# A change to a kernel

A Trainium2 kernel in raw Bass. Each change is traced through the code before it is run; then its result is given, and at the end why.

## The inputs

From the reference program:

~~~python
D_MODEL = 1024
BATCH = 1
SEQ = 256
DEPTH = 2
MEM_LEN = 256
N_BRANCHES = 4
MIX_WIDTH = D_MODEL // N_BRANCHES
HEAD_DIM = 64
MIX_HEADS = MIX_WIDTH // HEAD_DIM
NSA_CMP_LEN = 32
NSA_CMP_STRIDE = 16
NSA_SLC_LEN = 64
NSA_TOP_N = 8
NSA_WINDOW = 512
Q_BLOCK = 128
FORCE_BONUS = 1e4
N_BUCKETS = 32
MAX_DISTANCE = 128
RET_CHUNK = 128
ROPE_BASE = 10000.0
RET_NORM_EPS = 1e-5
RWKV_DECAY_LORA = 32
RWKV_AAA_LORA = 32
RWKV_GATE_LORA = 64
RWKV_GN_EPS = 64e-5
RWKV_SIZES = (MIX_WIDTH, MIX_WIDTH, MIX_WIDTH, RWKV_DECAY_LORA, RWKV_AAA_LORA, RWKV_GATE_LORA)
RWKV_COLS = sum(RWKV_SIZES)
CONV_WIDTH = 3
XA_HEADS = 4
XA_HEAD_DIM = D_MODEL // XA_HEADS
D_FF = 4 * D_MODEL
IN_SIZES = (MIX_WIDTH, 6 * HEAD_DIM, 3 * MIX_HEADS, 4 * MIX_WIDTH, RWKV_COLS, 3 * MIX_WIDTH, N_BRANCHES * D_MODEL)
IN_COLS = sum(IN_SIZES)
RMS_EPS = 1e-6
NEG_INF = -1e30
DEPTH_2 = 1
D_MIX = D_MODEL
SB_HEAD_DIM = 64
D_SB = D_MIX // 2
SB_HEADS = D_SB // SB_HEAD_DIM
BLOCK_Q = 128
LRU_BLOCKS = 4
def setup_inputs(seed=0):
    out = dict(first_inputs(seed))
    for name, value in second_inputs(seed + 1).items():
        if name != "x":
            out[name + "_2"] = value
    return out
def setup_inputs(seed=0):
    import zlib
    import numpy as np
    out = dict(_drawn_inputs(seed))
    spreads = {}
    factors = {'nsa_cmp_pe': 4.692,
     'ret_norm_g': 5.121,
     'rwkv_w2': 3.081,
     'rwkv_a0': 2.768,
     'rwkv_k_k': 5.525,
     'rwkv_k_a': 4.495,
     'rwkv_ln_g': 5.468,
     'rwkv_ln_b': 5.367,
     'ln_xa_pre': 2.763,
     'ln_xa_post': 2.814,
     'ln_mlp_pre': 2.766,
     'ln_mlp_post': 2.922,
     'q_norm_g_2': 8.0,
     'k_norm_g_2': 6.375,
     'lru_conv_b_2': 6.573,
     'lru_wa_2': 2.692,
     'lru_ba_2': 22.869,
     'lru_bx_2': 8.0,
     'conf_dw_b_2': 5.305,
     'conf_ln_g_2': 4.628,
     'conf_ln_b_2': 64.0,
     'conf_pw_b_2': 6.47,
     'norm2_g_2': 4.125}
    for name, (base, spread) in spreads.items():
        noise = np.random.default_rng([zlib.crc32(name.encode()), seed]).standard_normal(out[name].shape)
        drawn = base * np.exp(spread * noise) if base else spread * noise
        out[name] = jnp.asarray(drawn.astype(out[name].dtype))
    for name, factor in factors.items():
        out[name] = (out[name] * factor).astype(out[name].dtype)
    return out
~~~

## The kernel

This version passes the check below. Parts that the changes do not touch are left out, as marked.

~~~python
import collections
import itertools
import math
from contextlib import ExitStack
import numpy as np
import concourse.bass as bass
from concourse import mybir
F32 = mybir.dt.float32
FR = mybir.dt.float32r
ALU = mybir.AluOpType
ACT = mybir.ActivationFunctionType
AX = mybir.AxisListType
MUL, ADD, SUB, MAX = ALU.mult, ALU.add, ALU.subtract, ALU.max
RING = 4
UNIT = 2048
ARENA = 17632
NEG = -1e30
LOOK = 2
MORE = 2
KEYS = 2
CAP = 64
class Cols:
    def __init__(self, items):
        self.at, self.n = {}, 0
# ... lines 25 to 36 left out
PAR2_COLS = Cols([("qg", 1), ("kg", 1), ("cw", 8), ("cb", 2),
                   ("wa", 256), ("wx", 256), ("ba", 2), ("bx", 2), ("lam", 2), ("db", 2),
                   ("lng", 2), ("lnb", 2), ("pw", 512), ("pb", 2), ("og", 8), ("rt", 288)])
# ... lines 40 to 63 left out
    put("iota", np.tile(np.arange(CAP, dtype=np.float32), (128, 1)))
# ... lines 65 to 67 left out
    half = 32
# ... lines 69 to 98 left out
    kc, vc, ks, vs, kw, vw = [list(range(256 + 64 * i, 320 + 64 * i)) for i in range(6)]
# ... lines 100 to 112 left out
    big, wide, half = [(8, 256)] * 2, [(4, 512)] * 2, [(2, 1024)] * 2
    out = []
    for _ in range(2):
# ... lines 116 to 126 left out
        self.sem, self.n = sem, 0
        self.way, self.at = "both", {"both": {}, "few": {}, "many": {}}
    def __call__(self, *name):
        self.n += 1
        self.at[self.way][name] = self.n
        return 1
    def mark(self, *name):
        self.at[self.way][name] = self.n
# ... lines 135 to 138 left out
    def then_inc(self, sem, n):
        return self
# ... lines 141 to 143 left out
    def wait_ge(self, sem, value):
        if value > self.seen.get(sem.name, 0):
            self.seen[sem.name] = value
            if self.e is not None:
                self.e.wait_ge(sem, value)
    def matmul(self, o, a, b, start, stop, skip_group_check=False):
        return Nothing() if self.e is None else self.e.matmul(o, a, b, start=start, stop=stop,
                                                              skip_group_check=skip_group_check)
    def transpose(self, o, a, ident):
        return Nothing() if self.e is None else self.e.transpose(o, a, ident)
    def activation(self, o, a, f, bias=0.0, scale=1.0, accum_out=None):
# ... lines 155 to 158 left out
        return self.e.activation(o, a, f, bias=bias, scale=scale, accum_out=accum_out)
    def tensor_tensor(self, o, a, b, op):
        return Nothing() if self.e is None else self.e.tensor_tensor(o, a, b, op)
# ... lines 162 to 168 left out
        return Nothing() if self.e is None else self.e.scalar_tensor_tensor(out=o, in0=a, scalar=s, in1=b,
                                                                            op0=op0, op1=op1)
# ... lines 171 to 180 left out
    def dma_start(self, o, a):
        return Nothing() if self.e is None else self.e.dma_start(o, a)
class Banks:
    def __init__(self):
        self.now = {"turn": list(range(8)), "had": {}}
# ... lines 186 to 190 left out
    def keep(self, name):
        b, before = self.take(name)
# ... lines 193 to 198 left out
class Layer:
    pass
def build(nc, W, CW, CS, CO, PR, PR2, GB, x_in, mem_in, out, scratch, bias_d, gate_d):
    ctx = ExitStack()
# ... lines 203 to 213 stand in the diff
        gn = sb("gn", 1024)
        with nc.sbuf_tensor("arena", [128, ARENA], F32) as arena:
            pass
        rounded = sb("rounded", ARENA, FR)
        psum = ctx.enter_context(nc.psum_tensor("psum", [128, 8, 512], F32))
        def sem(name):
# ... lines 220 to 226 stand in the diff
        s_gain, s_post, s_mem, s_par2, s_out = (sem(n) for n in ("gain_in", "post_in", "mem_in", "par2_in", "out_done"))
        P, A, V, G = Count(s_pe), Count(s_act), Count(s_dve), Count(s_pool)
        engines = (P, A, V, G)
        banks = collections.defaultdict(int)
        freed = {}
        def C(name):
            o, n = SHAPE_COLS.at[name]
            return cst[:, o:o + n]
# ... lines 235 to 246 left out
        Xv = X[:, :].rearrange("p (t d) -> p t d", t=2)
# ... lines 248 to 251 left out
        def half(b, q=None):
            v = psum[:, b, :].rearrange("p (q n) -> p q n", q=2)
            return v if q is None else v[:, q, :]
        def heads4(b):
            return psum[:, b, :].rearrange("p (h n) -> p h n", h=4)
        def flat(ap):
            return ap.rearrange("p a b -> p (a b)")
        def again(ap, c):
            return flat(ap)[:, 512 * c:512 * c + 512].rearrange("p (h n) -> p h n", h=4)
        ar = {"n": 0, "top": ARENA}
        def al(*dims, of=arena):
            n = int(np.prod(dims))
            o = ar["n"]
            ar["n"] += n
            assert ar["n"] <= ar["top"], (ar["n"], ar["top"])
            v = of[:, o:o + n]
            if len(dims) == 2:
                v = v.rearrange("p (a b) -> p a b", a=dims[0])
            if len(dims) == 3:
                v = v.rearrange("p (a b c) -> p a b c", a=dims[0], b=dims[1])
            return v
# ... lines 273 to 279 left out
        for l in range(2):
# ... lines 281 to 287 left out
            lower = ar["n"]
# ... lines 289 to 314 left out
            beside = ar["n"]
# ... lines 316 to 363 left out
        b2.st = [[al(2, 384) for _ in range(2)] for _ in range(3)]
        b2.rec = [al(2, 256) for _ in range(5)] + [al(2, 8), al(4)]
        b2.cnf = [al(2, 256), al(2, 256), al(1, 256)]
        b2.q = [b2.rec[3], b2.rec[4]]
# ... lines 368 to 394 stand in the diff
        n_units = len(units)
        u_moe = n_units - 192
        u_taps = u_moe - 8
        n_ring = u_moe + LOOK
        def slot_of(u):
            if u < n_ring + RING:
                return u % RING, u - RING
            if u < n_ring + RING + MORE:
                return RING + u - n_ring - RING, None
# ... lines 404 to 437 stand in the diff
                    of, n = freed[before]
                    pe.wait_ge(of.sem, n)
                banks[name] = b
                return b
            def mm(o, pairs, start=True, stop=True, skip=False):
                n = len(pairs)
                for i, (a, b) in enumerate(pairs):
                    ins = pe.matmul(o, a, b, start and i == 0, stop and i == n - 1, skip)
                return ins
# ... lines 447 to 453 left out
            def unit():
# ... lines 455 to 461 stand in the diff
                n = wh.shape[2] // 128
# ... lines 463 to 468 left out
            def proj_rows(rhs, *name):
                u, wh, wl = unit()
# ... lines 471 to 478 left out
            def norm(xn, *name):
                for t in range(2):
                    for j in range(2):
                        b = bank(*name, t, j)
                        pe.wait_ge(s_dve, V[(*name, "xn", t)])
# ... lines 484 to 487 left out
            def tok_out(lhs, *name, between=None):
# ... lines 489 to 491 left out
                for q in range(4):
                    u, wh, wl = unit()
# ... lines 494 to 502 left out
            def stats(src, *name):
                b = bank(*name)
                mm(psum[:, b, :], [(C("bones"), flat(src))]).then_inc(s_pe, P(*name))
# ... lines 506 to 521 left out
            for l in range(2):
# ... lines 523 to 792 left out
                acc = {(t, j): bank("mlpout", l, t, j, keep=True) for t in range(2) for j in range(2)}
# ... lines 794 to 796 left out
                def down(g):
                    for j in range(2):
                        u, wh, wl = unit()
                        pe.wait_ge(s_dve, V["hh", g, 2, l])
                        for t in range(2):
                            ts = slice(128 * t, 128 * t + 128)
                            ins = mm3(psum[:, acc[t, j], :], [((hh[g % 2][0][:, k, ts], hh[g % 2][1][:, k, ts]),
                                                              (wh[:, k, :], wl[:, k, :])) for k in range(4)],
                                      start=g == 0, stop=g == 7)
                            ins.then_inc(s_pe, P("mlpout", l, t, j))
                        P.mark("unit", u)
                    P.mark("down", g, l)
# ... lines 809 to 854 left out
            def group_norm(i, n, sqa):
                b = bank("gn", i)
                pe.wait_ge(s_dve, V["gnsq", i])
                mm(psum[:, b, 0:256], [(C("ones"), sqa[:, j, :]) for j in range(n)]).then_inc(s_pe, P("gn", i))
# ... lines 859 to 869 stand in the diff
                        ins = mm(half(banks["cu",], j), [(w[:, i, :], b2.zu[:, j, k:k + 256])], start=k == 0, stop=k == 30)
                ins.then_inc(s_pe, P("cu"))
                P.mark("unit", u)
            cu, ct1, _ = b2.cnf
# ... lines 874 to 933 left out
            pe.wait_ge(s_dve, V["n2"])
# ... lines 935 to 938 left out
            pe.wait_ge(s_dve, V["gw"])
            mm(psum[:, b, 0:32], [(C("s_lt_t"), mo.mk[:, 0, :])])
# ... lines 941 to 1024 stand in the diff
                def expert_in(e):
                    for nm in ("dg", "du"):
                        two = [unit() for _ in range(2)]
# ... lines 1028 to 1037 left out
                def expert_out(e):
                    for j in range(2):
                        u, wh, wl = unit()
# ... lines 1041 to 1050 left out
                for e in range(32):
                    if e < 31:
                        expert_in(e + 1)
# ... lines 1054 to 1062 stand in the diff
            def gone(*name):
                freed[name] = (A, A.n)
# ... lines 1065 to 1081 stand in the diff
                    act(n.rs[:, 2 + t:3 + t], n.rs[:, t:t + 1], ACT.Sqrt, *name, "rt", t, bias=C("eps6"), scale=1.0 / 1024)
            def norm_cut(dst, *name):
# ... lines 1084 to 1088 left out
            def post_add(name, l, rs, tmp):
                for j in range(2):
                    for t in range(2):
                        ac.wait_ge(s_pe, P[name, l, t, j])
                        act(tmp[:, 0:512], psum[:, banks[name, l, t, j], :], ACT.Square, name, "sq", t, j, l,
                            acc=rs[:, 2 * t + j:2 * t + j + 1])
# ... lines 1095 to 1101 left out
            ac.dma_start(par[:, :], PR).then_inc(s_par, 16)
            ac.dma_start(Xv, x_in.rearrange("b (t p) d -> p (b t) d", t=2)).then_inc(s_x, 16)
# ... lines 1104 to 1497 left out
            ac.wait_ge(s_dve, V["n2", "xn", 1])
# ... lines 1499 to 1506 left out
            def store(*name):
                ac.wait_ge(s_dve, V[name])
# ... lines 1509 to 1575 stand in the diff
                    for i in (0, 2):
# ... lines 1577 to 1592 left out
                    unit()
# ... lines 1594 to 1608 stand in the diff
                ve.tensor_copy(o, a).then_inc(s_dve, V(*name))
# ... lines 1610 to 1621 left out
            def gone(*name):
                freed[name] = (V, V.n)
            def lower(dst, src, *name):
                tt(dst[1], src, dst[0].bitcast(F32), SUB, *name)
# ... lines 1626 to 1640 stand in the diff
                    rec(n.rs[:, 2 + t:3 + t], n.rs[:, 2 + t:3 + t])
                    ve.wait_ge(s_gain, 16 * (gain_of["".join(map(str, name))] + 1))
                    stt(n.xn[:, t, :], src[:, t, :], n.rs[:, 2 + t:3 + t], gn[:, :], MUL, MUL, *name, "xn", t)
            def norm_cut(dst, *name, full=None):
                for t in range(2):
                    for j in range(2):
                        sl = (slice(None), slice(4 * j, 4 * j + 4), slice(128 * t, 128 * t + 128))
                        pv = heads4(banks[(*name, t, j)])
                        ve.wait_ge(s_act, A[(*name, "hi", t, j)])
# ... lines 1650 to 1653 left out
            def post_add(name, l, gb, n, rs, tmp):
# ... lines 1655 to 1659 left out
                for t in range(2):
                    for j in range(2):
                        js = slice(512 * j, 512 * j + 512)
# ... lines 1663 to 1665 left out
            def wide(ap, n):
# ... lines 1667 to 1671 left out
            for l in range(2):
# ... lines 1673 to 1675 left out
                if l == 0:
                    for h in range(4):
                        ve.wait_ge(s_pe, P["bias", h])
# ... lines 1679 to 2148 left out
            for t in range(2):
                for j in range(2):
                    js = slice(512 * j, 512 * j + 512)
# ... lines 2152 to 2160 left out
            lg, oh, l3, gw, oh1, mk_, posm = mo.lg, mo.oh, mo.l3, mo.gw, mo.oh1, mo.mk, mo.posm
# ... lines 2162 to 2192 left out
            ts(mo.flag, mo.flg[:, 0:1], CAP + 0.5, None, ALU.is_gt, None, "flag")
            tt(posm, psum[:, b, 0:64].rearrange("p (t n) -> p t n", t=2), mk_, MUL)
            tt(posm, posm, mk_, ADD)
# ... lines 2196 to 2252 stand in the diff
                    for i in (0, 2):
                        unit()
                        ve.wait_ge(s_act, A["dg", e, i])
                        stt(sg[:, i:i + 2, :], sg[:, i:i + 2, :], 1.0, half(banks["dg", e, i]), ADD, MUL)
# ... lines 2257 to 2264 left out
                def expert_out(e):
                    for j in range(2):
                        unit()
                        for t in range(2):
                            xs = Xv[:, t, 512 * j:512 * j + 512]
# ... lines 2270 to 2278 left out
        def pool(gp, branch):
            def gain(name):
                i = gain_of[name]
                gp.dma_start(gn[:, 0:1024], GB[rows[i]:rows[i] + 1, :].broadcast_to([128, 1024])).then_inc(s_gain, 16)
            def post(dst, i):
                gp.dma_start(dst[:, 0:1024], GB[i:i + 1, :].broadcast_to([128, 1024])).then_inc(s_post, 16)
            def gates(l):
                for n in range(16):
# ... lines 2287 to 2291 left out
                    gp.dma_start(gate_d[:, 512 * g:512 * g + 512], flat(layers[l].stg[n % 2])).then_inc(s_gate[n % 2], 16)
# ... lines 2293 to 2301 left out
            for l in range(2):
# ... lines 2303 to 2312 left out
                gp.dma_start(flat(L.cw), CW[l]).then_inc(s_cmp, 16)
# ... lines 2314 to 2320 left out
                gp.memset(flat(L.aPz), 0.0).then_inc(s_pool, G("aPz"))
                gp.memset(flat(L.rPz), 0.0).then_inc(s_pool, G("aPz0", l))
# ... lines 2323 to 2328 left out
                for m in range(4):
                    gp.dma_start(flat(L.Gt[:, 8 * m:8 * m + 8, :]), gate_d[:, 2048 * m:2048 * m + 2048]).then_inc(s_gin[m], 16)
                gp.dma_start(L.mem, mem_in.rearrange("b (t p) d -> p (b t) d", t=2)).then_inc(s_mem, 16)
                for m in BRANCHES[1:3]:
                    for jj in range(4):
                        js = slice(2 * jj, 2 * jj + 2)
                        gp.wait_ge(s_dve, V["merge", m, jj, l])
                        gp.wait_ge(s_pool, G.n)
                        gp.tensor_tensor(L.mg[:, js, :], L.mg[:, js, :], L.mt[:, js, :], ADD).then_inc(s_pool, G("sum", m, jj, l))
                gp.wait_ge(s_dve, V["mem", l, "xn", 1])
                gain(f"xa{l}")
                post(L.gb, 7 * l)
                gp.wait_ge(s_dve, V["xa", l, "xn", 1])
# ... lines 2342 to 2344 left out
                gp.wait_ge(s_dve, V["mlp", l, "xn", 1])
                gain("mix1" if l == 0 else "n1")
                gp.wait_ge(s_pe, P["mlp start", l])
                gp.wait_ge(s_act, A["mlp", l, "hi", 1, 1])
                gp.wait_ge(s_dve, V["mlp", l])
                if l:
                    gp.dma_start(par2, PR2).then_inc(s_par2, 16)
                post(L.gb2, 7 * l + 2)
# ... lines 2353 to 2370 stand in the diff
            branch(gp, (G,), few, many, ())
# ... lines 2372 to 2385 stand in the diff
            for u in range(1, n_ring + RING + MORE):
                if u == n_ring + RING:
                    sp.wait_ge(s_pe, P["b2 end"])
                    sp.wait_ge(s_act, A["ynorm", 0])
                    sp.wait_ge(s_dve, V["b2 end"])
# ... lines 2391 to 2423 left out
        for _ in range(2):
# ... lines 2425 to 2430 left out
        def _(eng):
            sync(Seq(eng), fork)
        @block.gpsimd
        def _(eng):
            pool(Seq(eng), fork)
        @block.scalar
        def _(eng):
            scalar(Seq(eng), fork)
        @block.tensor
        def _(eng):
            tensor(Seq(eng), fork)
        @block.vector
        def _(eng):
# ... lines 2444 to 2482 left out
    put("og", tiles(i["out_norm_g_2"][0], 8))
# ... lines 2484 to 2487 left out
    plan, parts = pieces(), []
# ... lines 2489 to 2560 left out
~~~

## The check

Each version is built for the chip and then run in the instruction-level simulator with its race detector on. The run must end, and the outputs must be finite and agree with the reference within bounds. A version can fail by a data race, a semaphore race, a deadlock, NaN or inf, wrong values, a read of memory that it has not written, or a refusal by the build. The simulator fills memory that was never written with NaN and refuses most reads of bytes that still belong to an earlier tile.

## Change 1, to the kernel above

~~~diff
--- before.py
+++ after.py
@@ -203,11 +203,15 @@
     with ctx:
         def sb(name, n, dt=F32):
             return ctx.enter_context(nc.sbuf_tensor(name, [128, n], dt))
-        ring = sb("ring", RING * UNIT)
+        with nc.sbuf_tensor("ring", [128, RING * UNIT], F32) as ring:
+            pass
+        ring_low = sb("ring_low", RING * UNIT, FR)
         cst = sb("cst", SHAPE_COLS.n)
         par = sb("par", PAR_COLS.n)
         X = sb("resid", 2048)
         hl = sb("hl", 3 * 4096, FR)
+        with nc.sbuf_tensor("ht_raw", [128, 4096], F32) as ht_raw:
+            pass
         ht = sb("ht", 4096, FR)
         ax = sb("ax", 4096, FR)
         hx = sb("hx", 1024, FR)
@@ -220,7 +224,7 @@
             return ctx.enter_context(nc.semaphore(name))
         s_pe, s_act, s_dve, s_pool = sem("tensor_done"), sem("scalar_done"), sem("vector_done"), sem("pool_done")
         s_const, s_par, s_x, s_once = sem("const_in"), sem("par_in"), sem("x_in"), sem("once_in")
-        s_w = [sem(f"weights_in{n}") for n in range(RING + MORE)]
+        s_w = [sem(f"weights_in{n}") for n in range(RING + 2 * MORE)]
         s_hank, s_bias, s_cmp, s_rope, s_decay = (sem(n) for n in ("hankel", "bias_in", "cmp_in", "rope_in", "decay_in"))
         s_gate = [sem(f"gate_out{n}") for n in range(2)]
         s_gin = [sem(f"gate_in{n}") for n in range(4)]
@@ -368,27 +372,35 @@
         b2.sq, b2.rb = b2.rec[1], b2.rec[2]
         ar["n"] = 0
         mo = Place()
-        slots = [ring[:, UNIT * n:UNIT * n + UNIT] for n in range(RING)] + [al(UNIT) for _ in range(MORE)]
+        slots = [ring[:, UNIT * n:UNIT * n + UNIT] for n in range(RING)]
+        lows = [ring_low[:, UNIT * n:UNIT * n + UNIT] for n in range(RING)]
+        for _ in range(MORE):
+            lows.append(rounded[:, ar["n"]:ar["n"] + UNIT])
+            slots.append(al(UNIT))
+        for n in range(MORE):
+            lows.append(ht[:, UNIT * n:UNIT * n + UNIT])
+            slots.append(ht_raw[:, UNIT * n:UNIT * n + UNIT])
         mo.dsg = arena[:, ar["n"]:ar["n"] + 1024].rearrange("p (k n) -> p k n", k=4)
         mo.XS = [al(2, 1024, of=rounded) for _ in range(2)]
-        third = rounded[:, ar["n"]:ar["n"] + 2048]
+        odd = [rounded[:, ar["n"]:ar["n"] + 2048]]
         mo.hf = al(8, 256)
-        out_of = rounded[:, ar["n"]:ar["n"] + 3072]
         mo.n2 = Place()
-        ye = al(3072)
-        mo.n2.xn, mo.n2.junk, mo.n2.rs = ye[:, 0:2048].rearrange("p (t d) -> p t d", t=2), ye[:, 2048:3072], al(8)
-        mo.YE = [tuple(out_of[:, 1024 * n + 512 * i:1024 * n + 512 * i + 512] for i in range(2)) for n in range(3)]
+        mo.YE = [rounded[:, ar["n"] + 1024 * i:ar["n"] + 1024 * i + 1024] for i in range(2)]
+        mo.n2.xn = al(2, 1024)
+        odd.append(rounded[:, ar["n"]:ar["n"] + 2048])
+        mo.n2.junk = al(2048)[:, 0:1024]
+        mo.n2.rs = al(8)
         mo.lg, mo.oh, mo.l3, mo.s4, mo.gw = al(2, 36), al(2, 4), al(2, 32), al(2, 16), al(2, 32)
         mo.oh1, mo.mk, mo.posm, mo.flg = al(2, 32), al(2, 32), al(2, 32), al(4)
         mo.flag = mo.flg[:, 1:2].bitcast(mybir.dt.int32)
-        mo.gs = al(4)
-        mo.gu, mo.sg = [al(512) for _ in range(3)], al(256)
+        mo.gs = al(32)
+        assert ar["n"] <= ARENA - PAR2_COLS.n
+        mo.gu, mo.sg, mo.hid = gn[:, 0:1024], par[:, 0:256], par[:, 256:512]
         ar["top"] = ARENA
-        mo.OH = [al(2, 256, of=rounded) for _ in range(2)]
-        mo.OG = [gn[:, 512 * g:512 * g + 512].rearrange("p (t n) -> p t n", t=2) for g in range(2)]
+        mo.OH = [al(2, 512, of=rounded) for _ in range(2)]
         mo.SE = [al(2, 128, of=rounded) for _ in range(3)]
-        pairs = [ax[:, 0:2048], ax[:, 2048:4096], third]
-        mo.XE = [x.rearrange("p (k e s t) -> p k e s t", k=8, e=2, s=2) for x in pairs]
+        mo.XE = [[ax[:, 0:2048], ax[:, 2048:4096]], odd]
+        mo.XE = [[x.rearrange("p (k n) -> p k n", k=4) for x in xs] for xs in mo.XE]
         mo.aT = [hx[:, 512 * g:512 * g + 512].rearrange("p (k s t) -> p k s t", k=4, s=2) for g in range(2)]
         units = [u for us in pieces() for u in us]
         at_w = list(itertools.accumulate([0] + [128 * k * w for k, w in units]))
@@ -404,34 +416,47 @@
             n, _ = slot_of(u - RING - MORE)
             return n, u - RING - MORE
         slot_at, slot_had, landed = {}, {}, {}
-        times = [0] * (RING + MORE)
-        for u in range(n_units):
-            slot_at[u], had = slot_of(u)
-            slot_had[u] = had if had is not None and had >= 0 else None
-            times[slot_at[u]] += 16
-            landed[u] = times[slot_at[u]]
+        for way in ("few", "many"):
+            times = [0] * len(slots)
+            for u in range(n_units):
+                n, had = slot_of(u)
+                m = u - n_ring - RING
+                if way == "few" and m >= MORE:
+                    n = (m + RING) % len(slots)
+                    n = n if n >= RING else (n_ring + n) % RING
+                    had = u - len(slots) if m >= 2 * MORE else None
+                times[n] += 16
+                slot_at[way, u], landed[way, u] = n, times[n]
+                slot_had[way, u] = had if had is not None and had >= 0 else None
+        def way():
+            return "few" if P.way == "few" else "many"
         hls = [hl[:, 4096 * i:4096 * i + 4096] for i in range(3)]
+        uppers = [hls[(u_moe + 2 + i) % 3][:, 2048 * j:2048 * j + 2048] for i in range(3) for j in range(2)]
         def whole(u):
             return u_taps <= u < u_taps + 4
-        def halves_of(u, wide):
-            if not wide or u < u_moe + LOOK:
-                before = u - 3
-                while whole(before):
-                    before -= 3
-                return hls[u % 3], before
-            turn = [hls[(u_moe + i) % 3] for i in range(3)] + [ht[:, :]]
-            at = u - u_moe
-            return turn[at % 4], (u - 3 if at == 2 else u - 4) if at != 3 else None
-        def parts(u, wide):
+        def before(u):
+            m = u - n_ring
+            if P.way == "few" and m >= 0:
+                return u_moe - 1 if m < 2 else u_moe if m < 4 else u_moe + 1 if m < 6 else u - 6
+            u -= 3
+            while whole(u):
+                u -= 3
+            return u
+        def parts(u):
             k, w = units[u]
-            s, _ = halves_of(u, wide)
-            n = k * w
-            return (s[:, 0:n].rearrange("p (k n) -> p k n", k=k), s[:, 2048:2048 + n].rearrange("p (k n) -> p k n", k=k))
+            if P.way == "few" and u >= n_ring:
+                hi, lo = uppers[(u - n_ring) % 6], lows[slot_at["few", u]]
+            else:
+                hi, lo = hls[u % 3][:, 0:2048], hls[u % 3][:, 2048:4096]
+            return tuple(x[:, 0:k * w].rearrange("p (k n) -> p k n", k=k) for x in (hi, lo))
+        def raw(u):
+            k, w = units[u]
+            return slots[slot_at[way(), u]][:, 0:k * w].rearrange("p (k n) -> p k n", k=k)
         rows = [GAINS.index(n) + 7 * l for l in range(2) for n in GAINS[3:]] + [14, 15]
         gain_of = {name: i for i, name in enumerate(["mix0", "mem0", "xa0", "mlp0", "mix1", "mem1", "xa1", "mlp1", "n1", "n2"])}
         def tensor(pe, branch):
             turn = Banks()
-            now = {"unit": 0, "wide": False}
+            now = {"unit": 0}
             def bank(*name, keep=False):
                 b, before = turn.keep(name) if keep else turn.take(name)
                 if before in freed:
@@ -455,7 +480,7 @@
                 u = now["unit"]
                 now["unit"] = u + 1
                 pe.wait_ge(s_dve, V["lo", u])
-                return u, *parts(u, now["wide"])
+                return u, *parts(u)
             def proj(rhs, *name):
                 u, wh, wl = unit()
                 b = bank(*name)
@@ -859,11 +884,11 @@
             def taps(n):
                 u = now["unit"]
                 now["unit"] = u + 1
-                pe.wait_ge(s_w[slot_at[u]], landed[u])
+                pe.wait_ge(s_w[slot_at["many", u]], landed["many", u])
                 if n == 0:
                     bank("cu", keep=True)
                     pe.wait_ge(s_dve, V["zu"])
-                w = slots[slot_at[u]].rearrange("p (k n) -> p k n", k=16)
+                w = raw(u)
                 for i in range(16):
                     j, k = divmod(16 * n + i, 31)
                     if j < 2:
@@ -941,84 +966,102 @@
             mm(psum[:, b, 32:64], [(C("ones"), mo.mk[:, 0, :]), (C("s_lt_t"), mo.mk[:, 1, :])])
             mm(psum[:, b, 64:96], [(C("ones"), mo.mk[:, 0, :]), (C("ones"), mo.mk[:, 1, :])]).then_inc(s_pe, P("counts"))
             def few():
-                now["wide"] = True
-                acc = {(t, j): bank("moe", t, j, keep=True) for t in range(2) for j in range(2)}
-                def gather(g, *ks):
-                    for k in ks:
-                        b = bank("gather", g, k)
-                        pe.wait_ge(s_dve, V["oh", g])
-                        pe.wait_ge(s_dve, V["xl"])
+                for n in range(8):
+                    bank("few", n, keep=True)
+                into, beside = 4, 6
+                acc = {(t, j): 2 * t + j for t in range(2) for j in range(2)}
+                def gather(g, i, b):
+                    pe.wait_ge(s_dve, V["oh", g])
+                    pe.wait_ge(s_dve, V["xl"])
+                    for k in (2 * i, 2 * i + 1):
                         for s in range(2):
-                            ins = mm(psum[:, b, 256 * s:256 * s + 256],
-                                     [(mo.XS[s][:, t, 128 * k:128 * k + 128], mo.OH[g % 2][:, t, :]) for t in range(2)])
-                        ins.then_inc(s_pe, P("gather", g, k))
+                            o = psum[:, b + k % 2, :].rearrange("p (e s n) -> p e s n", e=4, s=2)[:, :, s, :]
+                            for t in range(2):
+                                oh = mo.OH[g % 2][:, t, :].rearrange("p (e s n) -> p e s n", e=4, s=2)[:, :, 0, :]
+                                ins = pe.matmul(o, mo.XS[s][:, t, 128 * k:128 * k + 128], oh, t == 0, t == 1)
+                    ins.then_inc(s_pe, P("gather", g, i))
                 def place(e):
-                    b = bank("place", e)
-                    i = 128 * (e % 2)
-                    pe.wait_ge(s_pool, G["og", e // 2])
+                    g, i = divmod(e, 4)
+                    b = beside + 1
+                    pe.wait_ge(s_dve, V["oh", g])
                     for t in range(2):
-                        ins = pe.transpose(psum[:, b, 128 * t:128 * t + 128], mo.OG[e // 2 % 2][:, t, i:i + 128], C("ident"))
+                        ins = pe.transpose(psum[:, b, 128 * t:128 * t + 128],
+                                           mo.OH[g % 2][:, t, 128 * i:128 * i + 128].bitcast(F32), C("ident"))
+                    if i == 0:
+                        for n in range(4):
+                            ins = mm(psum[:, b, 256 + n:257 + n],
+                                     [(mo.OH[g % 2][:, t, 128 * n:128 * n + 128].bitcast(F32), mo.gw[:, t, e + n:e + n + 1])
+                                      for t in range(2)])
                     ins.then_inc(s_pe, P("place", e))
                 def gate_up(e, q):
-                    p, i = e // 2, e % 2
-                    b = bank("gu", e, q)
+                    g, i = divmod(e, 4)
                     for c in range(2):
                         u, wh, wl = unit()
-                        pe.wait_ge(s_act, A["x", p, 4 * c + 3])
+                        pe.wait_ge(s_act, A["x", g, 2 * c + 1])
                         for k in range(4):
-                            x = mo.XE[p % 3][:, 4 * c + k, i, :, :].rearrange("p s t -> p (s t)")
-                            pe.matmul(psum[:, b, :], x, wh[:, k, :], c == 0 and k == 0, False)
-                            ins = pe.matmul(psum[:, b, :], x, wl[:, k, :], False, c == 1 and k == 3)
+                            x = mo.XE[g % 2][c][:, k, 128 * i:128 * i + 128]
+                            pe.matmul(psum[:, into + q, :], x, wh[:, k, :], c == 0 and k == 0, False)
+                            ins = pe.matmul(psum[:, into + q, :], x, wl[:, k, :], False, c == 1 and k == 3)
                         ins.then_inc(s_pe, P("gu", e, q))
                         P.mark("unit", u)
                 def turn_(e):
-                    b = bank("turn", e)
-                    pe.wait_ge(s_act, A["gu", e, 1])
+                    pe.wait_ge(s_act, A["gu", e])
                     for q in range(2):
                         for k in range(4):
-                            ins = mm(half(b, q)[:, CAP * k:CAP * k + CAP],
-                                     [(mo.gu[(2 * e + q) % 3][:, 128 * k:128 * k + 128], C("fold"))])
+                            ins = mm(half(beside, q)[:, CAP * k:CAP * k + CAP],
+                                     [(mo.gu[:, 512 * q + 128 * k:512 * q + 128 * k + 128], C("fold"))])
                     ins.then_inc(s_pe, P("turn", e))
                 def down(e):
                     for j in range(2):
                         u, wh, wl = unit()
-                        b = bank("ye", e, j)
                         pe.wait_ge(s_dve, V["aT", e])
                         for k in range(4):
                             a = mo.aT[e % 2][:, k, :, :].rearrange("p s t -> p (s t)")
-                            pe.matmul(psum[:, b, :], a, wh[:, k, :], k == 0, False)
-                            ins = pe.matmul(psum[:, b, :], a, wl[:, k, :], False, k == 3)
-                        ins.then_inc(s_pe, P("ye", e, j))
+                            pe.matmul(psum[:, beside + j, :], a, wh[:, k, :], k == 0, False)
+                            ins = pe.matmul(psum[:, beside + j, :], a, wl[:, k, :], False, k == 3)
+                        ins.then_inc(s_pe, P("ye", e))
                         P.mark("unit", u)
                 def scatter(e):
-                    pe.wait_ge(s_dve, V["SE", e])
-                    for j in range(2):
-                        pe.wait_ge(s_dve, V["YE", e, j])
-                        for t in range(2):
+                    pe.wait_ge(s_act, A["SE", e])
+                    pe.wait_ge(s_dve, V["YE", e])
+                    for t in range(2):
+                        for j in range(2):
                             for s in range(2):
-                                ins = pe.matmul(psum[:, acc[t, j], :], mo.SE[e % 3][:, t, :], mo.YE[(2 * e + j) % 3][s],
+                                ins = pe.matmul(psum[:, acc[t, j], :], mo.SE[e % 3][:, t, :], mo.YE[s][:, 512 * j:512 * j + 512],
                                                 e == 0 and s == 0, e == 31 and s == 1)
-                            ins.then_inc(s_pe, P("moe", t, j))
-                        P.mark("scatter", e, j)
-                gather(0, *range(8))
+                        ins.then_inc(s_pe, P("moe", t))
+                    P.mark("scatter", e)
+                for i in range(4):
+                    if i >= 2:
+                        pe.wait_ge(s_act, A["x", 0, i - 2])
+                    gather(0, i, beside if i % 2 else into)
+                pe.wait_ge(s_act, A["x", 0, 3])
                 place(0)
+                pe.wait_ge(s_act, A["gs", 0])
+                gather(1, 0, beside)
                 gate_up(0, 0)
                 gate_up(0, 1)
                 for e in range(32):
-                    g = e // 4 + 1
+                    g, i = divmod(e + 5, 4)
                     if e < 31:
+                        pe.wait_ge(s_act, A["gu", e])
                         gate_up(e + 1, 0)
+                    if e:
+                        pe.wait_ge(s_dve, V["YE", e - 1])
+                    else:
+                        pe.wait_ge(s_act, A["x", 1, 0])
                     turn_(e)
                     if e < 31:
                         place(e + 1)
-                    if g < 8 and e % 4 in (1, 2):
-                        gather(g, *((0, 1) if e % 4 == 1 else (4, 5)))
-                    if e < 31:
                         gate_up(e + 1, 1)
-                    if g < 8 and e % 4 in (1, 2):
-                        gather(g, *((2, 3) if e % 4 == 1 else (6, 7)))
+                        pe.wait_ge(s_act, A["SE", e + 1])
+                        pe.wait_ge(s_dve, V["hid", e])
+                    if g < 8:
+                        gather(g, i, beside)
                     if e:
                         scatter(e - 1)
+                    if g < 8:
+                        pe.wait_ge(s_act, A["x", g, i])
                     down(e)
                 scatter(31)
             def many():
@@ -1054,9 +1097,10 @@
                     expert_out(e)
             branch(pe, (P,), few, many, (now, turn.now))
         def scalar(ac, branch):
-            now = {"unit": 0, "split": 0, "look": LOOK, "wide": False}
-            def act(o, a, f, *name, bias=0.0, scale=1.0, acc=None):
-                ac.wait_ge(s_act, A.n)
+            now = {"unit": 0, "split": 0}
+            def act(o, a, f, *name, bias=0.0, scale=1.0, acc=None, after=True):
+                if after:
+                    ac.wait_ge(s_act, A.n)
                 ac.activation(o, a, f, bias, scale, acc).then_inc(s_act, A(*name))
             def copy(o, a, *name):
                 act(o, a, ACT.Copy, *name)
@@ -1065,17 +1109,17 @@
             def unit():
                 u = now["unit"]
                 now["unit"] = u + 1
-                while now["split"] <= min(u + now["look"], n_units - 1):
-                    v = now["split"]
-                    now["split"] = v + 1
-                    if whole(v):
-                        continue
-                    s, before = halves_of(v, now["wide"])
-                    n = units[v][0] * units[v][1]
-                    ac.wait_ge(s_w[slot_at[v]], landed[v])
-                    if before is not None and before >= 0:
-                        ac.wait_ge(s_pe, P["unit", before])
-                    copy(s[:, 0:n], slots[slot_at[v]][:, 0:n], "hi", v)
+                while now["split"] <= min(u + LOOK, n_units - 1):
+                    upper()
+            def upper():
+                v = now["split"]
+                now["split"] = v + 1
+                if whole(v):
+                    return
+                ac.wait_ge(s_w[slot_at[way(), v]], landed[way(), v])
+                if before(v) >= 0:
+                    ac.wait_ge(s_pe, P["unit", before(v)])
+                act(parts(v)[0], raw(v), ACT.Copy, "hi", v, after=False)
             def norm(src, n, *name):
                 for t in range(2):
                     act(n.junk, src[:, t, :], ACT.Square, *name, "sq", t, acc=n.rs[:, t:t + 1])
@@ -1509,67 +1553,62 @@
                 ac.dma_start(out.rearrange("b (t p) d -> p (b t) d", t=2), Xv).then_inc(s_out, 16)
                 ac.wait_ge(s_out, 16)
             def few():
-                now["wide"], now["look"] = True, LOOK + 1
-                def gather(g, *ks):
-                    for k in ks:
-                        ac.wait_ge(s_pe, P["gather", g, k])
-                        for i in range(2):
-                            p = 2 * g + i
-                            if p >= 3:
-                                ac.wait_ge(s_pe, P["gu", 2 * p - 5, 1])
-                            copy(mo.XE[p % 3][:, k, :, :, :], psum[:, banks["gather", g, k], :].rearrange(
-                                "p (s e t) -> p e s t", s=2, e=4)[:, 2 * i:2 * i + 2, :, :], "x", p, k)
-                        gone("gather", g, k)
+                into, beside = 4, 6
+                def cut(n):
+                    for _ in range(n):
+                        if now["split"] < n_units:
+                            upper()
+                def pair(b):
+                    return flat(psum[:, b:b + 2, :])
+                def gather(g, i, b):
+                    ac.wait_ge(s_pe, P["gather", g, i])
+                    act(flat(mo.XE[g % 2][i // 2][:, 2 * (i % 2):2 * (i % 2) + 2, :]), pair(b), ACT.Copy, "x", g, i, after=False)
                 def place(e):
                     ac.wait_ge(s_pe, P["place", e])
-                    if e:
-                        ac.wait_ge(s_dve, V["aT", e - 1])
-                    act(mo.sg, psum[:, banks["place", e], 0:256], ACT.Copy, "gs", e, scale=2.0,
-                        acc=mo.gs[:, e % 4:e % 4 + 1])
-                def gate_up(e, q):
-                    n = 2 * e + q
-                    unit()
-                    unit()
-                    ac.wait_ge(s_pe, P["gu", e, q])
-                    if n >= 3:
-                        ac.wait_ge(s_pe, P["turn", (n - 3) // 2])
-                    act(mo.gu[n % 3], psum[:, banks["gu", e, q], :], ACT.Copy, "gu", e, q,
-                        scale=mo.gs[:, e % 4:e % 4 + 1] if q else 1.0)
-                    gone("gu", e, q)
+                    act(flat(mo.SE[e % 3]), psum[:, beside + 1, 0:256], ACT.Copy, "SE", e, after=False)
+                    if e % 4 == 0:
+                        act(mo.gs[:, e:e + 4], psum[:, beside + 1, 256:260], ACT.Copy, "gs", e // 4, scale=2.0, after=False)
+                def gate_up(e):
+                    ac.wait_ge(s_pe, P["gu", e, 1])
+                    act(mo.gu, pair(into), ACT.Copy, "gu", e, after=False)
                 def turn_(e):
                     ac.wait_ge(s_pe, P["turn", e])
-                    act(mo.sg, half(banks["turn", e], 0), ACT.Silu, "sg", e)
-                    ac.wait_ge(s_dve, V["sgu", e])
-                    if e >= 2:
-                        ac.wait_ge(s_pe, P["ye", e - 2, 1])
-                    copy(mo.aT[e % 2][:, :, 0, :], mo.sg.rearrange("p (k n) -> p k n", k=4), "aT", e)
+                    if e:
+                        ac.wait_ge(s_dve, V["hid", e - 1])
+                    act(mo.sg, half(beside, 0), ACT.Silu, "sg", e, after=False)
                 def down(e):
-                    for j in range(2):
-                        n = 2 * e + j
-                        unit()
-                        ac.wait_ge(s_pe, P["ye", e, j])
-                        if n >= 3:
-                            ac.wait_ge(s_pe, P["scatter", (n - 3) // 2, (n - 3) % 2])
-                        copy(mo.YE[n % 3][0], psum[:, banks["ye", e, j], :], "YE", e, j)
-                gather(0, *range(8))
+                    ac.wait_ge(s_pe, P["ye", e])
+                    if e:
+                        ac.wait_ge(s_pe, P["scatter", e - 1])
+                    ac.wait_ge(s_act, A["gs", e // 4])
+                    act(mo.YE[0], pair(beside), ACT.Copy, "YE", e, scale=mo.gs[:, e:e + 1], after=False)
+                for i in range(4):
+                    gather(0, i, beside if i % 2 else into)
+                cut(2)
                 place(0)
-                gate_up(0, 0)
-                gate_up(0, 1)
+                gather(1, 0, beside)
+                cut(2)
+                gate_up(0)
+                cut(2)
                 for e in range(32):
-                    g = e // 4 + 1
-                    if e < 31:
-                        gate_up(e + 1, 0)
+                    g, i = divmod(e + 5, 4)
+                    if e:
+                        down(e - 1)
+                    cut(2)
                     turn_(e)
                     if e < 31:
                         place(e + 1)
-                    if g < 8 and e % 4 in (1, 2):
-                        gather(g, *((0, 1) if e % 4 == 1 else (4, 5)))
+                    cut(2)
                     if e < 31:
-                        gate_up(e + 1, 1)
-                    if g < 8 and e % 4 in (1, 2):
-                        gather(g, *((2, 3) if e % 4 == 1 else (6, 7)))
-                    down(e)
-                store("few")
+                        gate_up(e + 1)
+                    if g < 8:
+                        gather(g, i, beside)
+                    cut(2)
+                down(31)
+                for t in range(2):
+                    ac.wait_ge(s_dve, V["few", t])
+                    ac.dma_start(out[0, 128 * t:128 * t + 128, :], Xv[:, t, :]).then_inc(s_out, 16)
+                ac.wait_ge(s_out, 32)
             def many():
                 sg = mo.dsg
                 def expert_in(e):
@@ -1594,15 +1633,17 @@
                 store("many")
             branch(ac, (A,), few, many, (now,))
         def vector(ve, branch):
-            now = {"unit": 0, "split": 0, "look": LOOK, "wide": False}
-            def tt(o, a, b, op, *name):
-                ve.wait_ge(s_dve, V.n)
+            now = {"unit": 0, "split": 0}
+            def tt(o, a, b, op, *name, after=True):
+                if after:
+                    ve.wait_ge(s_dve, V.n)
                 ve.tensor_tensor(o, a, b, op).then_inc(s_dve, V(*name))
             def ts(o, a, s1, s2, op0, op1, *name):
                 ve.wait_ge(s_dve, V.n)
                 ve.tensor_scalar(o, a, s1, s2, op0, op1).then_inc(s_dve, V(*name))
-            def stt(o, a, s, b, op0, op1, *name):
-                ve.wait_ge(s_dve, V.n)
+            def stt(o, a, s, b, op0, op1, *name, after=True):
+                if after:
+                    ve.wait_ge(s_dve, V.n)
                 ve.scalar_tensor_tensor(o, a, s, b, op0, op1).then_inc(s_dve, V(*name))
             def copy(o, a, *name):
                 ve.wait_ge(s_dve, V.n)
@@ -1626,15 +1667,16 @@
             def unit():
                 u = now["unit"]
                 now["unit"] = u + 1
-                while now["split"] <= min(u + now["look"], n_units - 1):
-                    v = now["split"]
-                    now["split"] = v + 1
-                    if whole(v):
-                        continue
-                    s, _ = halves_of(v, now["wide"])
-                    n = units[v][0] * units[v][1]
-                    ve.wait_ge(s_act, A["hi", v])
-                    tt(s[:, 2048:2048 + n], slots[slot_at[v]][:, 0:n], s[:, 0:n].bitcast(F32), SUB, "lo", v)
+                while now["split"] <= min(u + LOOK, n_units - 1):
+                    lower_part()
+            def lower_part():
+                v = now["split"]
+                now["split"] = v + 1
+                if whole(v):
+                    return
+                hi, lo = parts(v)
+                ve.wait_ge(s_act, A["hi", v])
+                tt(lo, raw(v), hi.bitcast(F32), SUB, "lo", v, after=False)
             def norm(src, n, *name):
                 for t in range(2):
                     ve.wait_ge(s_act, A[(*name, "rt", t)])
@@ -2196,57 +2238,51 @@
             gone("counts")
             ts(posm, posm, -1.0, None, ADD, None, "posm")
             def few():
-                now["wide"], now["look"] = True, LOOK + 1
+                into, beside = 4, 6
+                def cut(n):
+                    for _ in range(n):
+                        if now["split"] < n_units:
+                            lower_part()
                 def prep(g):
+                    if g >= 2:
+                        ve.wait_ge(s_pe, P["place", 4 * g - 5])
                     for t in range(2):
-                        if g >= 2:
-                            ve.wait_ge(s_pe, P["gather", g - 2, 7])
-                            ve.wait_ge(s_pool, G["og", 2 * g - 3])
-                        tt(mo.OH[g % 2][:, t, :].rearrange("p (e n) -> p e n", e=4),
-                           posm[:, t, 4 * g:4 * g + 4].unsqueeze(2).broadcast_to([128, 4, 64]),
-                           C("iota").unsqueeze(1).broadcast_to([128, 4, 64]), ALU.is_equal, "oh", g)
-                def place(e):
-                    b = banks["place", e]
-                    ve.wait_ge(s_act, A["gs", e])
-                    if e >= 3:
-                        ve.wait_ge(s_pe, P["scatter", e - 3, 1])
-                    ts(mo.SE[e % 3], psum[:, b, 0:256].rearrange("p (t n) -> p t n", t=2), 0.0, None, ALU.is_gt, None, "SE", e)
-                    gone("place", e)
+                        for s in range(2):
+                            tt(mo.OH[g % 2][:, t, :].rearrange("p (e s n) -> p e s n", e=4, s=2)[:, :, s, :],
+                               posm[:, t, 4 * g:4 * g + 4].unsqueeze(2).broadcast_to([128, 4, 64]),
+                               C("iota").unsqueeze(1).broadcast_to([128, 4, 64]), ALU.is_equal, "oh", g, after=False)
                 def turn_(e):
-                    b = banks["turn", e]
                     ve.wait_ge(s_act, A["sg", e])
-                    tt(mo.sg, mo.sg, half(b, 1), MUL, "sgu", e)
-                    gone("turn", e)
-                    ve.wait_ge(s_act, A["aT", e])
-                    lower((mo.aT[e % 2][:, :, 0, :], mo.aT[e % 2][:, :, 1, :]), mo.sg.rearrange("p (k n) -> p k n", k=4),
-                          "aT", e)
+                    tt(mo.hid, mo.sg, half(beside, 1), MUL, "hid", e)
+                    if e >= 2:
+                        ve.wait_ge(s_pe, P["ye", e - 2])
+                    hi, lo = (mo.aT[e % 2][:, :, s, :] for s in range(2))
+                    hid = mo.hid.rearrange("p (k n) -> p k n", k=4)
+                    copy(hi, hid)
+                    tt(lo, hid, hi.bitcast(F32), SUB, "aT", e)
                 def down(e):
-                    for j in range(2):
-                        unit()
-                        ve.wait_ge(s_act, A["YE", e, j])
-                        lower(mo.YE[(2 * e + j) % 3], psum[:, banks["ye", e, j], :], "YE", e, j)
-                        gone("ye", e, j)
+                    ve.wait_ge(s_act, A["YE", e])
+                    stt(mo.YE[1], flat(psum[:, beside:beside + 2, :]), mo.gs[:, e:e + 1], mo.YE[0].bitcast(F32), MUL, SUB,
+                        "YE", e, after=False)
+                ve.wait_ge(s_dve, V["posm"])
                 prep(0)
-                place(0)
-                for _ in range(4):
-                    unit()
+                prep(1)
+                cut(6)
                 for e in range(32):
-                    if e < 31:
-                        unit()
-                        unit()
+                    cut(1)
+                    if e:
+                        down(e - 1)
+                    cut(1)
+                    if e % 4 == 3 and e < 27:
+                        prep((e + 5) // 4)
                     turn_(e)
-                    if e % 4 == 0 and e < 28:
-                        prep(e // 4 + 1)
-                    if e < 31:
-                        place(e + 1)
-                        unit()
-                        unit()
-                    down(e)
+                    cut(4)
+                down(31)
                 for t in range(2):
+                    ve.wait_ge(s_pe, P["moe", t])
                     for j in range(2):
                         js = slice(512 * j, 512 * j + 512)
-                        ve.wait_ge(s_pe, P["moe", t, j])
-                        tt(Xv[:, t, js], Xv[:, t, js], psum[:, banks["moe", t, j], :], ADD, "few")
+                        tt(Xv[:, t, js], Xv[:, t, js], psum[:, 2 * t + j, :], ADD, "few", t, after=False)
             def many():
                 sg = mo.dsg
                 def expert_in(e):
@@ -2353,18 +2389,6 @@
             gp.wait_ge(s_dve, V["n1", "xn", 1])
             gain("n2")
             def few():
-                for p in range(16):
-                    g, i = divmod(2 * p, 4)
-                    gp.wait_ge(s_dve, V["oh", g])
-                    if p >= 2:
-                        gp.wait_ge(s_pe, P["place", 2 * p - 3])
-                    for t in range(2):
-                        o = mo.OH[g % 2][:, t, 64 * i:64 * i + 128].rearrange("p (e n) -> p e n", e=2).bitcast(F32)
-                        og = mo.OG[p % 2][:, t, :].rearrange("p (e s n) -> p e s n", e=2, s=2)
-                        for s in range(2):
-                            gp.wait_ge(s_pool, G.n)
-                            gp.tensor_tensor(og[:, :, s, :], o, mo.gw[:, t, 2 * p:2 * p + 2].unsqueeze(2).broadcast_to([128, 2, 64]),
-                                             MUL).then_inc(s_pool, G("og", p))
                 gp.wait_ge(s_gain, 16 * len(rows))
             def many():
                 gp.wait_ge(s_gain, 16 * len(rows))
@@ -2372,14 +2396,13 @@
         def sync(sp, branch):
             def load(u):
                 k, w = units[u]
-                had = slot_had[u]
-                if had is not None and whole(had):
+                n, had = slot_at[way(), u], slot_had[way(), u]
+                if had is not None and (whole(had) or P.way == "few" and had >= n_ring):
                     sp.wait_ge(s_pe, P["unit", had])
                 elif had is not None:
                     sp.wait_ge(s_dve, V["lo", had])
-                sp.dma_start(slots[slot_at[u]][:, 0:k * w],
-                             bass.AP(tensor=W.tensor, offset=at_w[u], ap=[[k * w, 128], [1, k * w]])
-                             ).then_inc(s_w[slot_at[u]], 16)
+                sp.dma_start(slots[n][:, 0:k * w], bass.AP(tensor=W.tensor, offset=at_w[u], ap=[[k * w, 128], [1, k * w]])
+                             ).then_inc(s_w[n], 16)
             load(0)
             sp.wait_ge(s_x, 16)
             sp.wait_ge(s_const, 16)
~~~

### Trace

1. Hunks in order.
 - Allocation: `ring_low` and `ht` (FR) sit over the F32 names `ring` and `ht_raw`; `s_w` grows to 8.
 - Slots: 4 ring, 2 arena, 2 in `ht_raw`, each with a `lows` twin. `third`, `OG` and `YE` are re-laid; `OH` doubles to (2,512); `gu` moves to `gn`; `sg` and `hid` move to `par`.
 - Schedule: `slot_at`, `slot_had`, `landed` keyed by way; `before`, `raw`, `uppers` are new and `parts` is rewritten.
 - PE `few`: fixed banks, acc 0-3, `into` 4-5, `beside` 6-7.
 - ACT `few`: `upper`, `cut`, paired-bank copies, `SE` and `gs` from bank 7.
 - DVE `few`: `lower_part`, `prep`, `hid`, `YE`.
 - Pool: the OG loop is removed. SP: `load` keyed by way.

2. Space. Slots 4096, XS 4096 → 8192, hf → 10240, xn → 12288, junk → 14336, rs → 14344, router tiles 240 and 196 → 14780, `gs` 32 → 14812. `PAR2_COLS` sums to 1346, so the assert limit is 16286: met. OH 2048 → 16860, SE 768 → 17628, against 17632 (70512 bytes of 70528). It fits. OH[1] and SE cover par2 bytes, including `rt`; its router use must precede the counts, and `prep` starts after `posm`.

3. Do slots 0-7 turn correctly? For m = u − n_ring − 4: m=0,1 → slots 4,5; m=2,3 → 6,7 with no predecessor; m=4 → n=0 → ring slot n_ring%4, had = n_ring; m=8 → slot 4, had = n_ring+4. Each predecessor owns that slot. Since the lower half now lies in the slot, `load` waits `P["unit", had]` rather than `V["lo", had]`, which covers PE's reads. The loads of u < n_ring+6 get the same slot either way.
 The first loads into `ht` have no wait in `load`; they rest on the fork waiting for the flag. The fork's lines, and how it sets `P.way`, are left out.

4. Upper halves: m=0,1 overwrite the two halves of hls[(u_moe+2)%3], last used by u_moe−1; m=2,3 by u_moe; m=4,5 by u_moe+1; then u−6. `before` names exactly these. `lower_part` subtracts in place at equal addresses after `A["hi", v]`, so the raw value is not lost early.

5. Deadlock? Call r = u − u_moe. ACT cuts r2,3, then r4,5 (needs unit r0), then `gate_up(0)`, then r6,7. Trip e begins at r = 8+6e. PE uses 4+6e..7+6e for `gate_up(e+1)` and 8+6e, 9+6e for `down(e)`. DVE has 4+6e..7+6e from the previous trip. At e=1, ACT `down(0)` needs r8,9 lowered, which DVE did at e=0. DVE's r10..13 wait for ACT past its gather, whose PE wait `V["hid", e]` precedes those cuts. At e=31 the `cut` limit stops at n_units. No cycle.

6. Arithmetic. Each gather bank holds (e,s,n) for one k; `pair` makes two 512-wide rows, and 128 columns at 128·i are high and low parts of one expert. OH is written in both s copies, so the transpose gives SE with both row halves. The gate matmul gives `gw` per row, scaled by 2.0, and scaling after down replaces scaling `gu`; both are linear. `gs` has 32 columns. The sums agree.

7. Operands: STT for YE has one PSUM input; the one-column gate matmuls use F32 on both sides; ACT reads over two adjacent banks in one free dimension. The number of `par` columns is left out.

8. SBUF reuse. `SE[(e+1)%3]` was read by scatter(e−2); ACT's `down(e-1)` waits `P["scatter", e-2]` earlier in the same trip. `mo.gu` is rewritten after `P["turn", e]`, `sg` after `V["hid", e-1]`, aT after `P["ye", e-2]`, YE after scatter e−1. `prep(2)` at e=3 waits `P["place", 3]`, the last read of OH[0]. XE[0] is refilled from e=3, past gate_up of expert 3. These are closed.

9. PSUM banks 4-6. `gate_up(e+1, 0)` waits `A["gu", e]`. `turn_` waits `V["YE", e-1]`, which itself follows `A["YE", e-1]`. Bank 6 is released to the gather by `V["hid", e]`, after both readers.

10. Bank 7 has two readers after `place(e)`: first `"SE", e`, then, if e%4 == 0, `act(mo.gs[:, e:e + 4], psum[:, beside + 1, 256:260], ...)` under `"gs", e // 4`. Is the second covered before PE reuses the bank? The prologue covers it: `pe.wait_ge(s_act, A["gs", 0])` stands before `gather(1, 0, beside)`. In the loop PE has only `pe.wait_ge(s_act, A["SE", e + 1])`, one count lower than the gs read.

11. Run e=3. ACT: `down(2)`, cut r26,27, `turn_(3)`, then place(4): SE 4 at count c, gs 1 at count c+1. PE: `place(4)`, `gate_up(4, 1)`, wait s_act ≥ c, wait `V["hid", 3]`, then divmod(8,4) = (2,0), so `gather(2, 0, beside)`. Its odd k writes all of bank 7; s=0 and inner e=2 gives columns 256-319, the very columns 256-259 that gs reads.

12. Could another wait order it? `gate_up(4, 1)` needs lo of r24,25, cut by ACT at e=2. `V["hid", 3]` depends on `A["sg", 3]`, issued by ACT before place(4). `V["oh", 2]` comes from `prep(2)`, before `turn_(3)` on DVE, and needs only `P["place", 3]`. `A["x", 1, ...]` is older. `scatter(2)` follows the gather, as does `A["x", 2, 0]`. Nothing reaches count c+1. ACT's strict FIFO orders gs after SE, but does not tell PE that gs finished.

13. The same gap recurs at e=7, 11, 15, 19 and 23. At e=27 there is no gather, and `down(27)` writes bank 7 after waits on SE 28, hid 27, aT 27 and unit loads, again none at gs 7. The Trainium skill's PSUM page says hardware does not arbitrate a bank access shared by TensorE and ScalarE, and asks for a semaphore guard per bank.

14. Weighing: space, slots, progress and arithmetic hold on the printed lines. The unordered pair is ACT's gs read of bank 7 against PE's gather write. In time the read probably finishes first, so values would likely be right, but no semaphore makes it so, and a detector working from ordering should report it at expert 4. The forecast is a data race. The remaining doubt is whether the detector judges by ordering or by actual overlap.

Verdict before the run: it fails with a data race (chance of passing: 20 in 100).

### Result

The version failed with a data race.

~~~text
PsumBankConflict: PSUM bank conflict (core 0): PE WRITE(psum) and the earlier Activation READ(psum) both use PSUM bank 7, partitions 0-31, and nothing orders them: the earlier instruction is Activation instruction #769 and engine PE is only synchronized with Activation instructions through #768.
Prior Instruction I-3523 : ACT Activation out=[dt.float32@arena_set+14784:[[17632, 128], [1, 4]]] in=[dt.float32@psum_set+3840:[[4096, 128], [1, 4]], 0, 2, 0] func=ActivationFunctionType.Copy  update:S[scalar_done]++1
Current Instruction I-15297 :  PE Matmult out=[dt.float32@psum_set+3584:[[4096, 128], [128, 4], [1, 64]]] in=[dt.float32r@rounded_set+14812:[[17632, 128], [128, 4], [1, 64]], dt.float32r@rounded_set+4224:[[17632, 128], [1, 128]]] start_tensor_calc=True stop_tensor_calc=False tile_size=(128, 128) tile_position=(0, 0) 
~~~

## Trying a fix

Steps 10 and 11 found it: Activation #769 is the `"gs", 1` read at psum 3840, bank 7; the Matmult at 3584 is k=1 of `gather(2, 0, beside)`; #768 is `"SE", 4`. PE must wait for `gs`; one in-loop wait also covers step 13's places.

~~~diff
--- before.py
+++ after.py
@@ -1056,4 +1056,5 @@
                         gate_up(e + 1, 1)
                         pe.wait_ge(s_act, A["SE", e + 1])
+                        pe.wait_ge(s_act, A["gs", (e + 1) // 4])
                         pe.wait_ge(s_dve, V["hid", e])
                     if g < 8:
~~~

For e + 1 divisible by 4 the new wait reaches the count just after `SE`, so both bank 7 reads precede the gather, or `down(27)` at e=27. Otherwise it names an older count and adds nothing. ACT issues `gs` straight after `SE`, needing only `P["place", e + 1]`, already issued, so no cycle arises. No space or count changes. The remaining risk is a later fault that the first one hid, or one in the left-out fork. Chance of passing: 77 in 100.

The patched version passed the check.

The run confirms that making PE also wait for `A["gs", (e + 1) // 4]` closes the reported conflict and leaves no fault in this check; the patched version was not run on a chip. It cures the fault. It gives up only the overlap of the `gs` read with the first matmuls of the gather, or with `scatter(26)` at e = 27. `down(27)` needs the same order, and the same line supplies it; no run tested that place alone.

## Why change 1 failed

The rule comes from the message: a PE write to a PSUM bank must be ordered, by a wait of PE's own or through another engine, after every earlier read by another engine of that bank in the same 32-partition quadrant. Here nothing else orders the pair, so a wait for the first of two ACT reads is too early by one count. Before the change, `place` had a bank from `bank(...)`, and PE waited on its `freed` entry when it took the bank again.

On a chip the Trainium skill's PSUM page says hardware does not arbitrate TensorE against ScalarE in one bank and quadrant and an overlap gives an error and wrong data. Whether these two would overlap in time is not run: four gather matmuls into bank 6 come first.

The trace in hindsight. Steps 10 to 12 decided it: they named the pair, trip e = 3 and the one-count gap.

Step 1 misnames two tiles, without effect on the verdict: `mo.OG` is removed, not re-laid, and `mo.hid` is new, not moved. Step 4 changes the meaning of m without saying so: there it is u − n_ring, as in `before`, and not step 3's u − n_ring − 4. Step 5 has two slips, neither touching the verdict. "r10..13 wait for ACT past its gather": at e = 0 ACT cuts r10,11 before its gather, and only r12,13 after it. "8+6e, 9+6e for `down(e)`" fails at e = 31: no `gate_up` precedes it, so `down(31)` uses r190,191, not 194,195.

Step 14's doubt, ordering or actual overlap, is settled for the checker: ordering. Step 13's repeats, including `down(27)`, were never reported, since the failing run stopped at the first; the wait in the patched version covers them too. Step 3 rested on the left-out fork.

To carry over. When one engine reads a PSUM bank with several instructions and another engine reuses the bank after a single counted wait, check that this wait, or another that orders the reuse, reaches the last of those reads, including reads issued only on some trips.
